# A change to a kernel

A Trainium2 kernel in Tile. Each change is traced through the code before it is run; then its result is given, and at the end why.

## The inputs

From the reference program:

~~~python
D_MODEL = 1024
BATCH = 1
SEQ = 1024
DEPTH = 1
DEC_BATCH = 1
DEC_SEQ = 64
PAST_LEN = 1024
CHUNK = 64
Q_BLOCK = 128
HEAD_DIM = 64
DIFF_HEADS = 4
SB_HEADS = 8
DIFF_WIDTH = DIFF_HEADS * 2 * HEAD_DIM
SB_WIDTH = SB_HEADS * HEAD_DIM
MIX_WIDTH = DIFF_WIDTH + SB_WIDTH
IN_WIDTH = 3 * MIX_WIDTH
D_FF = 4 * D_MODEL
EPS = 1e-6
NEG = -1e30
kernel_name = 'hymba_diff_stickbreaking_streaming_step'
_drawn_inputs = setup_inputs
def setup_inputs(seed: int = 0) -> dict:
    key = jax.random.key(seed)
    ks = jax.random.split(key, 24)
    f32 = jnp.float32
    nrm = lambda k, shape, s: jax.random.normal(k, shape, f32) * s
    gain = lambda k, shape: 1.0 + 0.1 * jax.random.normal(k, shape, f32)
    return {
        'x_prompt': nrm(ks[0], (BATCH, SEQ, D_MODEL), 1.0),
        'x_sample': nrm(ks[1], (DEC_BATCH, DEC_SEQ, D_MODEL), 1.0),
        'c_prompt': nrm(ks[2], (BATCH, D_MODEL), 1.0),
        'c_sample': nrm(ks[3], (DEC_BATCH, D_MODEL), 1.0),
        'cache_diff_k': nrm(ks[4], (DEPTH, DEC_BATCH, PAST_LEN, DIFF_HEADS, 2 * HEAD_DIM), 1.0),
        'cache_diff_v': nrm(ks[5], (DEPTH, DEC_BATCH, PAST_LEN, DIFF_HEADS, 2 * HEAD_DIM), 1.0),
        'cache_sb_k': nrm(ks[6], (DEPTH, DEC_BATCH, PAST_LEN, SB_HEADS, HEAD_DIM), 1.0),
        'cache_sb_v': nrm(ks[7], (DEPTH, DEC_BATCH, PAST_LEN, SB_HEADS, HEAD_DIM), 1.0),
        'w_ada': nrm(ks[8], (DEPTH, D_MODEL, 6 * D_MODEL), 0.2 * D_MODEL ** -0.5),
        'b_ada': nrm(ks[9], (DEPTH, 6 * D_MODEL), 0.02),
        'g_pre_mix': gain(ks[10], (DEPTH, D_MODEL)),
        'g_post_mix': gain(ks[11], (DEPTH, D_MODEL)),
        'w_in': nrm(ks[12], (DEPTH, D_MODEL, IN_WIDTH), D_MODEL ** -0.5),
        'lambda_q1': nrm(ks[13], (DEPTH, HEAD_DIM), 0.1),
        'lambda_k1': nrm(ks[14], (DEPTH, HEAD_DIM), 0.1),
        'lambda_q2': nrm(ks[15], (DEPTH, HEAD_DIM), 0.1),
        'lambda_k2': nrm(ks[16], (DEPTH, HEAD_DIM), 0.1),
        'diff_subln_g': gain(ks[17], (DEPTH, 2 * HEAD_DIM)),
        'w_out': nrm(ks[18], (DEPTH, MIX_WIDTH, D_MODEL), MIX_WIDTH ** -0.5),
        'g_pre_ffn': gain(ks[19], (DEPTH, D_MODEL)),
        'g_post_ffn': gain(ks[20], (DEPTH, D_MODEL)),
        'w_up': nrm(ks[21], (DEPTH, D_MODEL, D_FF), D_MODEL ** -0.5),
        'w_down': nrm(ks[22], (DEPTH, D_FF, D_MODEL), D_FF ** -0.5),
    }
def setup_inputs(seed=0):
    import zlib
    import numpy as np
    out = dict(_drawn_inputs(seed))
    spreads = {}
    factors = {'cache_sb_k': 8.0,
     'cache_sb_v': 5.734,
     'g_post_mix': 4.371,
     'lambda_q1': 8.0,
     'lambda_k1': 8.0,
     'lambda_q2': 8.0,
     'lambda_k2': 8.0,
     'diff_subln_g': 5.767,
     'g_pre_ffn': 3.845,
     'g_post_ffn': 4.733}
    for name, (base, spread) in spreads.items():
        noise = np.random.default_rng([zlib.crc32(name.encode()), seed]).standard_normal(out[name].shape)
        drawn = base * np.exp(spread * noise) if base else spread * noise
        out[name] = __import__('jax').numpy.asarray(drawn.astype(out[name].dtype))
    for name, factor in factors.items():
        out[name] = (out[name] * factor).astype(out[name].dtype)
    return out
~~~

## The kernel

This version passes the check below.

~~~python
from contextlib import ExitStack
from itertools import chain
import numpy as np
import concourse.bass as bass
import concourse.tile as tile
from concourse import mybir
from concourse.masks import make_identity
F32 = mybir.dt.float32
F32R = mybir.dt.float32r
BF16 = mybir.dt.bfloat16
AF = mybir.ActivationFunctionType
ALU = mybir.AluOpType
P = 128
D = 1024
KT = D // P
TP = 1024
TS = 64
PAST = 1024
DFF = 4096
EPS = 1e-6
LAM_INIT = 0.2
BIG = 1e30
GRP = ((0, 384), (384, 384), (768, 320))
NTT = 9
def fr(ap):
    return ap.bitcast(F32)
def build(tc, I, O):
    nc = tc.nc
    ctx = ExitStack()
    sb = ctx.enter_context(tc.tile_pool(name="sb", bufs=1))
    pp = ctx.enter_context(tc.tile_pool(name="pp", bufs=2, space=bass.MemoryType.PSUM))
    dr = ctx.enter_context(tc.tile_pool(name="dr", bufs=1, space=bass.MemoryType.DRAM))
    at = tc.tile_pool(name="at", bufs=1)
    atp = at.__enter__()
    BUFS = dict(h=6, w=6, raw=3, qk=10, v=2, s=11)
    def big(name, tag, shape, dt=F32R):
        return sb.tile(shape, dt, tag=tag, name=name, bufs=BUFS[tag])
    def small(shape, name, tag, dt=F32, bufs=2):
        return sb.tile(shape, dt, tag=tag, name=name, bufs=bufs)
    def brief(shape, name, tag, dt=F32, bufs=2):
        return atp.tile(shape, dt, tag=tag, name=name, bufs=bufs)
    def bank(name, tag):
        return pp.tile([P, 512], F32, tag=tag, name=name)
    load = nc.sync.dma_start
    mm = nc.tensor.matmul
    def split(src, hi, lo, eh=None, el=None):
        (eh or nc.scalar.copy)(hi, src)
        (el or nc.vector).tensor_tensor(lo, src, fr(hi), ALU.subtract)
    def halves(name, n=2):
        return [big(f"{name}_{i}", "s", [P, 512], F32) for i in range(n)]
    ident = sb.tile([P, P], F32, name="ident")
    make_identity(nc, ident)
    mhalf = sb.tile([P, 1], F32, name="mhalf")
    nc.vector.memset(mhalf, -0.5)
    zero = brief([P, P], "zero", "od", bufs=1)
    nc.vector.memset(zero, 0.0)
    def rstd(ss, rows, name, add=EPS, inv=1.0 / D):
        r = small([P, 1], name, "rs", bufs=4)
        nc.gpsimd.tensor_scalar(r[:rows], ss, inv, add, ALU.mult, ALU.add)
        nc.gpsimd.tensor_tensor(r[:rows], r[:rows], mhalf[:rows], ALU.pow)
        return r
    def sumsq(srcs, rows, name, scratch):
        ss = small([P, 2], name, "ss", bufs=4)
        for i, (a, jk) in enumerate(zip(srcs, scratch)):
            nc.scalar.activation(jk[:rows, : a.shape[-1]], a, AF.Square, accum_out=ss[:rows, i : i + 1])
        if len(srcs) == 2:
            nc.gpsimd.tensor_tensor(ss[:rows, 0:1], ss[:rows, 0:1], ss[:rows, 1:2], ALU.add)
        return ss[:rows, 0:1]
    x_p = I["x_prompt"].rearrange("b t d -> (b t) d")
    x_s = I["x_sample"].rearrange("b t d -> (b t) d")
    def x_rows(m):
        return (x_p[m * P : (m + 1) * P, :], P) if m < 8 else (x_s, TS)
    def load_halves(tiles, src, rows):
        for i, t in enumerate(tiles):
            load(t[:rows], src[:, 512 * i : 512 * i + 512])
    def group_tiles(name):
        return [[big(f"{name}{c}{g}", "h", [P, KT, 384]) for c in "hl"] for g in range(3)]
    def load_x(m):
        src, rows = x_rows(m)
        if m < 3:
            xs = halves(f"x{m}")
            load_halves(xs, src, rows)
        else:
            x = big(f"x{m}", "qk" if m < 8 else "v", [P, 1024], F32)
            load(x[:rows], src)
            xs = [x[:, :512], x[:, 512:]]
        return xs
    xn = [load_x(m) for m in range(3)]
    cs = brief([65, P], "cs", "mx", bufs=1)
    colT = sb.tile([P, 24], F32, name="colT")
    colE = brief([P, 24], "colE", "ms", bufs=1)
    for r0, a in (
        (49, I["c_prompt"]), (57, I["c_sample"]), (24, I["g_pre_mix"]), (0, I["g_pre_ffn"]),
        (32, I["b_ada"][:, : 2 * D]), (8, I["b_ada"][:, 3 * D : 5 * D]), (48, I["diff_subln_g"]),
    ):
        load(cs[r0 : r0 + a.shape[1] // P], a.rearrange("o (k p) -> (o k) p", p=P))
    sel = sb.tile([5, 2], F32, name="sel")
    load(sel, I["sel"])
    def norm_rows(xs, rows, name):
        xn = halves("xn" + name)
        r = rstd(sumsq([x[:rows] for x in xs], rows, "ss" + name, xn), rows, "rs" + name)
        for x, y in zip(xs, xn):
            nc.scalar.activation(y[:rows], x[:rows], AF.Copy, scale=r[:rows])
        return xn
    def norm_inplace(xs, m):
        rows = x_rows(m)[1]
        jk = [small([P, 512], f"jk{m}{i}", "ah") for i in range(2)]
        r = rstd(sumsq([x[:rows] for x in xs], rows, f"ssa{m}", jk), rows, f"rsa{m}")
        for x in xs:
            nc.vector.tensor_scalar(x[:rows], x[:rows], r[:rows], None, ALU.mult)
    def rows_T(x, rows, name, tag="tr"):
        ps = bank(f"pt{name}", tag)
        for i in range(4):
            nc.tensor.transpose(ps[:, i * P : i * P + rows], x[:rows, i * P : (i + 1) * P], ident[:rows, :rows])
        return ps.rearrange("p (k c) -> p k c", k=4)[:, :, :rows]
    ps = bank("pcol", "pj")
    nc.tensor.transpose(ps[:, :65], cs, ident[:65, :65])
    cv = ps[:, 49:65].rearrange("p (j k) -> p k j", j=2)
    sc = sb.tile([P, KT, 2], F32, name="sc")
    nc.scalar.activation(sc, cv, AF.Sigmoid)
    nc.vector.tensor_tensor(sc, sc, cv, ALU.mult)
    nc.vector.tensor_copy(colT, ps[:, :24])
    nc.vector.tensor_copy(colE, ps[:, 24:48])
    gsub = sb.tile([P, 1], F32, name="gsub")
    nc.vector.tensor_scalar(gsub, ps[:, 48:49], 1.0 - LAM_INIT, None, ALU.mult)
    sc4 = sb.tile([P, KT, 4], F32R, name="sc4")
    nc.scalar.copy(sc4[:, :, 0:2], sc)
    nc.vector.tensor_tensor(sc4[:, :, 2:4], sc, fr(sc4[:, :, 0:2]), ALU.subtract)
    gD = dr.tile([2, 4, 5, 256], F32, name="gD")
    w_ada = I["w_ada"][0].rearrange("(k p) n -> p k n", p=P)
    def ada_rows(c0, n, name, early=False, late=()):
        ps = bank("pa" + name, "pj")
        w = 1024 // n
        for q in range(KT // w):
            exact = early and q == 3
            raw = big(f"ar{name}{q}", "qk" if early else "raw", [P, w, n], F32)
            load(raw, w_ada[:, w * q : w * q + w, c0 : c0 + n])
            if not exact:
                hi, lo = big(f"ah{name}{q}", "w", [P, w, n]), big(f"al{name}{q}", "w", [P, w, n])
                split(raw, hi, lo)
            if q == 1 and late:
                late.pop()()
            for i in range(w):
                k = w * q + i
                if exact:
                    mm(ps[0:2, :n], lhsT=sc[:, k, :], rhs=raw[:, i, :], start=False, stop=(k == 7))
                else:
                    mm(ps[0:4, :n], lhsT=sc4[:, k, :], rhs=hi[:, i, :], start=(k == 0), stop=False)
                    mm(ps[0:4, :n], lhsT=sc4[:, k, :], rhs=lo[:, i, :], start=False, stop=(k == 7))
                yield n / 1200
        return ps
    def modulation(first, n, cols, name, early=False):
        A = sb.tile([P, KT, 2], F32, name="A" + name)
        B = sb.tile([P, KT, 2], F32, name="B" + name)
        w = n // P
        late = []
        def columns(ps, q, part, c0, nm):
            R = big("R" + nm, "s", [P, 512], F32) if early else brief([5, 256], "R" + nm, "R", bufs=1)
            nc.vector.tensor_copy(R[0:4, :n], ps[0:4, :n])
            ps = bank("pc" + nm, "pj")
            for i in range(w):
                mm(ps[:, 2 * i : 2 * i + 2], lhsT=R[0:4, i * P : (i + 1) * P], rhs=sel[0:4, 0:2], start=True, stop=True)
            col = lambda c: cols[:, c : c + w].unsqueeze(2).broadcast_to([P, w, 2])
            o = (B, A)[part][:, w * q : w * q + w, :]
            nc.vector.tensor_tensor(o, ps[:, 0 : 2 * w].rearrange("p (k j) -> p k j", j=2), col(8 + (c0 - first) // P), ALU.add)
            if part:
                nc.vector.scalar_tensor_tensor(o, o, 1.0, col(w * q), ALU.add, ALU.mult)
        def gen():
            for q in range(D // n):
                for part in range(2):
                    nm = f"{name}{q}{part}"
                    c0 = first + D * part + n * q
                    ps = yield from ada_rows(c0, n, nm, early, late)
                    late.append(lambda a=(ps, q, part, c0, nm): columns(*a))
                    if not early:
                        late.pop()()
            if late:
                late.pop()()
        return A, B, gen()
    def gate_rows(first, name, slot):
        for q in range(4):
            ps = yield from ada_rows(first + 256 * q, 256, f"{name}{q}")
            R = brief([5, 256], f"R{name}{q}", "R", bufs=1)
            load(R[4:5, :], I["b_ada"][:, first + 256 * q : first + 256 * q + 256])
            nc.vector.tensor_copy(R[0:4], ps[0:4, :256])
            load(gD[slot, q], R)
    def gate(gpost, name, slot, tag):
        GG = big("G" + name, tag, [P, 2, 1024], F32)
        for j, rows in ((0, P), (1, TS)):
            load(GG[:rows, j], gpost[0].partition_broadcast(rows))
        for half in range(2):
            R = small([5, 2, 256], f"RG{name}{half}", "al")
            load(R, gD[slot, 2 * half : 2 * half + 2].rearrange("q r c -> r q c"))
            cols = slice(512 * half, 512 * half + 512)
            for j, rows in ((0, P), (1, TS)):
                ps = bank(f"pg{name}{half}{rows}", "pj")
                mm(ps[:rows, :], lhsT=sel[:, j : j + 1].broadcast_to([5, rows]), rhs=R.rearrange("r q c -> r (q c)"), start=True, stop=True)
                nc.vector.tensor_tensor(GG[:rows, j, cols], ps[:rows, :], GG[:rows, j, cols], ALU.mult)
        return GG
    for m in range(3):
        norm_inplace(xn[m], m)
    xp = [[rows_T(xn[m][half], P, f"a{m}{half}", ("tr", "qk", "pv")[m]) for half in range(2)] for m in range(3)]
    A1, B1, ada1 = modulation(0, 512, colE, "m1", True)
    def split_T(x, half, dst, m, rows, el=None):
        g, off = m // 3, (m % 3) * P
        ks = slice(4 * half, 4 * half + 4)
        hi, lo = (a[:, ks, off : off + rows] for a in dst[g])
        split(x[:, :, :rows], hi, lo, el=el)
        if m == 8:
            nc.vector.tensor_tensor(dst[g][0][:, ks, 320:384], x[:, :, :rows], fr(hi), ALU.subtract)
    def modulated(ps, half, m, A, B, dst, name, el=None):
        rows, j = x_rows(m)[1], int(m == 8)
        xt = big(f"xt{name}{half}", "s", [P, 512], F32).rearrange("p (k c) -> p k c", k=4)
        for i in range(4):
            k = 4 * half + i
            o, a, b = xt[:, i, :rows], A[:, k, j : j + 1], B[:, k, j : j + 1]
            if i % 2 == 0:
                nc.vector.tensor_scalar(o, ps[:, i], a, b, ALU.mult, ALU.add)
            else:
                nc.scalar.activation(o, ps[:, i], AF.Identity, bias=b, scale=a)
        split_T(xt, half, dst, m, rows, el)
    def modulated_T(xn, m, A, B, dst, name, el=None):
        for half in range(2):
            modulated(rows_T(xn[half], x_rows(m)[1], f"{name}{half}"), half, m, A, B, dst, name, el)
    hT = group_tiles("h1")
    for n, m in ((19, 0), (4, 1), (4, 2)):
        for _ in range(n):
            next(ada1)
        modulated(xp[m][0], 0, m, A1, B1, hT, f"a{m}")
    for _ in ada1:
        pass
    for m in range(3):
        modulated(xp[m][1], 1, m, A1, B1, hT, f"a{m}")
    lam4 = small([P, 4, 64], "lam4", "ah")
    for i, n in enumerate(("lambda_q1", "lambda_k1", "lambda_q2", "lambda_k2")):
        load(lam4[:, i, :], I[n][0].partition_broadcast(P))
    nlam = sb.tile([P, 1], F32, name="nlam")
    lsum = sb.tile([P, 2], F32, name="lsum")
    for i in range(2):
        nc.vector.tensor_tensor(lam4[:, 2 * i, :], lam4[:, 2 * i, :], lam4[:, 2 * i + 1, :], ALU.mult)
        nc.scalar.activation(lam4[:, 2 * i + 1, :], lam4[:, 2 * i, :], AF.Copy, accum_out=lsum[:, i : i + 1])
    nc.scalar.activation(lsum, lsum, AF.Exp)
    nc.vector.tensor_tensor(nlam, lsum[:, 1:2], lsum[:, 0:1], ALU.subtract)
    nc.vector.tensor_scalar(nlam, nlam, -LAM_INIT, None, ALU.add)
    sgn = sb.tile([P, 1], F32, name="sgn")
    nc.vector.memset(sgn, 1.0)
    nc.vector.tensor_copy(sgn[64:128], nlam[64:128])
    w_in = I["w_in"][0].rearrange("(k p) n -> p k n", p=P)
    mixD = dr.tile([KT, P, TP + TS], F32, name="mixD")
    xD = dr.tile([NTT, P, D], F32, name="xD")
    smD = dr.tile([8, P, 2, TS], F32, name="smD")
    smV = dr.tile([8, TS, P], F32, name="smV")
    bd = atp.tile([P, 2, P], F32R, name="bd")
    for i in range(2):
        nc.scalar.copy(bd[:, i, :], zero)
    def weights(src, shape, name, tags=("w", "w"), el=None):
        raw = big(name + "r", "raw", shape, F32)
        hi, lo = big(name + "h", tags[0], shape), big(name + "l", tags[1], shape)
        load(raw, src)
        split(raw, hi, lo, el=el or nc.gpsimd)
        return hi, lo
    def dense_T(ps, w, act, g, per=1):
        n = GRP[g][1]
        (wh, wl), (hh, hl) = w, act[g]
        for k in range(KT):
            mm(ps[:, :n], lhsT=wh[:, k, :], rhs=hh[:, k, :n], start=(k == 0), stop=False)
            mm(ps[:, :n], lhsT=wh[:, k, :], rhs=hl[:, k, :n], start=False, stop=False)
            mm(ps[:, :n], lhsT=wl[:, k, :], rhs=hh[:, k, :n], start=False, stop=(k == 7))
            yield 3 * n / 2400
    def unit_cols(u):
        return (u * P, 512 + u * P, 1024 + u * P) if u < 4 else tuple(1536 + 512 * i + (u - 4) * P for i in range(3))
    def family(u):
        return (0, u * P) if u < 4 else (1, (u - 4) * P)
    kout, vout = (
        [O[f"{f}_{c}_{w}"].rearrange("l b t h d -> (l b t) (h d)") for w in ("prompt", "sample") for f in ("diff", "sb")]
        for c in "kv"
    )
    def natural(f, u, g, out, name):
        fam, uc = family(u)
        c0, n = GRP[g]
        nt = 3 if g < 2 else 2
        pt = bank("pn" + name, "tr")
        for i in range(nt):
            nc.tensor.transpose(pt[:, i * P : (i + 1) * P], f[:, i * P : (i + 1) * P], ident)
        if g == 2:
            nc.tensor.transpose(pt[:TS, 256:384], f[:, 256:320], ident)
        o = brief([P, 3, P], "o" + name, "vf", bufs=1)
        ptv = pt[:, :384].rearrange("p (t c) -> p t c", t=3)
        nc.vector.tensor_copy(o[:, :nt], ptv[:, :nt])
        load(out[fam][c0 : c0 + nt * P, uc : uc + P].rearrange("(t p) c -> p t c", p=P), o[:, :nt])
        if g == 2:
            nc.vector.tensor_copy(o[:TS, 2], ptv[:TS, 2])
            load(out[2 + fam][:, uc : uc + P], o[:TS, 2])
        return ptv, o
    U = [dict() for _ in range(8)]
    def proj_weights(u, i):
        c = unit_cols(u)[i]
        return weights(w_in[:, :, c : c + P], [P, KT, P], f"w{'qkv'[i]}{u}")
    def proj_q(u, g, wq):
        c0, n = GRP[g]
        qs = -0.125 if u < 4 else 0.125
        if g == 0:
            U[u]["Q"] = [big(f"Q{u}{m}", "qk", [P, TP]) for m in range(2)]
        Q = U[u]["Q"]
        ps = bank(f"pq{u}{g}", "pj")
        yield from dense_T(ps, wq, hT, g)
        w = min(n, TP - c0)
        for m in range(2):
            r, o = slice(64 * m, 64 * m + 64), slice(64 - 64 * m, 128 - 64 * m)
            nc.scalar.mul(Q[m][r, c0 : c0 + w], ps[r, :w], qs)
            nc.vector.scalar_tensor_tensor(Q[m][o, c0 : c0 + w], ps[r, :w], qs, fr(Q[m][r, c0 : c0 + w]), ALU.mult, ALU.subtract)
        if g == 2:
            qsm = brief([P, TS], f"qsm{u}", "ms", bufs=1)
            nc.scalar.mul(qsm, ps[:, 256:320], qs)
            load(smD[u, :, 0, :], qsm)
    def proj_k(u, g, wk):
        c0, n = GRP[g]
        if g == 0:
            U[u]["Kd"] = [big(f"K{u}{m}", "qk", [P, TP]) for m in range(2)]
            U[u]["Kl"] = big(f"Kl{u}", "qk", [P, TP])
        Kd, Kl = U[u]["Kd"], U[u]["Kl"]
        ps = bank(f"pk{u}{g}", "pj")
        yield from dense_T(ps, wk, hT, g)
        w = min(n, TP - c0)
        cols = slice(c0, c0 + w)
        kf = small([P, 384], f"kf{u}{g}", "kf", bufs=2)
        nc.scalar.copy(kf[:, :n], ps[:, :n])
        for m in range(2):
            r, o = slice(64 * m, 64 * m + 64), slice(64 - 64 * m, 128 - 64 * m)
            nc.scalar.copy(Kd[m][r, cols], ps[r, :w])
            nc.scalar.copy(Kd[m][o, cols], ps[r, :w])
            nc.vector.tensor_tensor(Kl[r, cols], ps[r, :w], fr(Kd[m][r, cols]), ALU.subtract)
        if g == 2:
            load(smD[u, :, 1, :], kf[:, 256:320])
        natural(kf, u, g, kout, f"k{u}{g}")
        yield 0.33
    def proj_v(u, g, wv):
        c0, n = GRP[g]
        if g == 0:
            U[u]["V"] = big(f"V{u}", "v", [P, 8, 2, P])
        V = U[u]["V"]
        ps = bank(f"pv{u}{g}", "pj")
        yield from dense_T(ps, wv, hT, g)
        vf = small([P, 384], f"vf{u}{g}", "kf", bufs=2)
        nc.scalar.copy(vf[:, :n], ps[:, :n])
        ptv, o = natural(vf, u, g, vout, f"v{u}{g}")
        if g == 2:
            load(smV[u], o[:TS, 2])
        ms = slice(3 * g, min(3 * g + 3, 8))
        src = ptv[:, : ms.stop - ms.start]
        if u < 4:
            h_, l_ = V[:, ms, 0, :], V[:, ms, 1, :]
        else:
            q4 = V.rearrange("p m a (b d) -> p m (a b) d", b=2)
            h_, l_ = q4[:, ms, 0::3, :], q4[:, ms, 1:3, :]
            src = src.rearrange("p t (a d) -> p t a d", a=2)
        split(src, h_, l_)
        yield 0.33
    PW = {}
    def proj(u, g):
        for i, f in enumerate((proj_q, proj_k, proj_v)):
            if g == 0 and (u, i) not in PW:
                PW[u, i] = proj_weights(u, i)
            for n, c in enumerate(f(u, g, PW[u, i])):
                yield c
                m = 3 * g + 3 + i
                if u == 0 and g < 2 and n in (0, 4):
                    if n == 0:
                        norm_inplace(xn[m], m)
                    else:
                        modulated_T(xn[m], m, A1, B1, hT, f"a{m}", nc.gpsimd)
                    yield 0.4
    def qk(u, m, t, c0, w, name):
        S = U[u]
        ps = bank(name, "qk")
        r, qt = slice(64 * m, 64 * m + 64), slice(P * t, P * t + P)
        mm(ps[:, :w], lhsT=S["Q"][m][:, qt], rhs=S["Kd"][m][:, c0 : c0 + w], start=True, stop=False)
        mm(ps[:, :w], lhsT=S["Q"][m][r, qt], rhs=S["Kl"][r, c0 : c0 + w], start=False, stop=True)
        return ps[:, :w]
    def chunks(W):
        return [(c, min(512, W - c)) for c in range(0, W, 512)]
    def transposed(srcs, name, kr=P):
        pt = bank("pt" + name, "tr")
        for i, a in enumerate(srcs):
            nc.tensor.transpose(pt[:kr, i * P : (i + 1) * P], a, ident)
        n = len(srcs) * P
        ah, al = (small([P, 512], f"{x}{name}", x, F32R, bufs=2) for x in ("ah", "al"))
        split(pt[:kr, :n], ah[:kr, :n], al[:kr, :n])
        return ah, al
    def apply_rows(po, parts, values):
        n = sum(len(p[0]) for p in parts)
        done = 0
        pend = []
        def times(ah, al, blocks, kr):
            nonlocal done
            for i in range(len(blocks)):
                v = values(done)
                mm(po[:, 0:256], lhsT=ah[:kr, i * P : (i + 1) * P], rhs=v.rearrange("p a d -> p (a d)"), start=(done == 0), stop=False, skip_group_check=True)
                mm(po[:, 0:P], lhsT=al[:kr, i * P : (i + 1) * P], rhs=v[:, 0, :], start=False, stop=(done == n - 1), skip_group_check=True)
                done += 1
        for blocks, kr, name, pre in parts:
            if pre:
                pre()
            pend.append((*transposed(blocks, name, kr), blocks, kr))
            yield 0.11 * len(blocks)
            if len(pend) == 2:
                times(*pend.pop(0))
                yield 0.8
        yield 0.1
        while pend:
            times(*pend.pop(0))
            yield 0.8
    tables = {}
    def exp_rows(e, mn, l, name):
        for i, a in enumerate(e):
            nc.scalar.activation(a, a, AF.Exp, bias=mn, scale=-1.0, accum_out=l[:, i : i + 1])
        for i in range(1, len(e)):
            nc.vector.tensor_tensor(l[:, 0:1], l[:, 0:1], l[:, i : i + 1], ALU.add)
    def to_mix(u, od, rows, c0, mx, dst, name):
        pt = bank(f"pm{name}", "tr")
        nc.tensor.transpose(pt[:, :rows], od[:rows], ident[:rows, :rows])
        nc.scalar.activation(mx, pt[:, :rows], AF.Copy, scale=gsub)
    mixes = {}
    class Diff:
        def __init__(self, u, t):
            self.u, self.t, self.name = u, t, f"{u}_{t}"
            self.cost = 0.33 * (t + 1) + 0.8 * (1 + t // 4) + 0.1
        def score(self):
            u, t = self.u, self.t
            if t == 0:
                tables[u] = big(f"T{u}", "raw", [P, 1024], F32)
                load(tables[u], I["dist"][u])
            T = tables[u]
            ch = chunks(P * (t + 1))
            self.e, self.l = [], []
            for m in range(2):
                s = halves(f"s{self.name}{m}", len(ch))
                e = [a[:, :w] for a, (_, w) in zip(s, ch)]
                mn = brief([P, 2], f"mn{self.name}{m}", "mn", bufs=4)
                for c, (c0, w) in enumerate(ch):
                    ps = qk(u, m, t, c0, w, f"pz{self.name}{m}{c}")
                    o = 896 - P * t + c0
                    nc.vector.tensor_tensor_reduce(
                        e[c], ps, T[:, o : o + w], op0=ALU.add, op1=ALU.min,
                        scale=1.0, scalar=(3e38 if c == 0 else mn[:, c - 1 : c]), accum_out=mn[:, c : c + 1])
                    yield 0.43 * w / 512
                l = brief([P, 2], f"l{self.name}{m}", "l", bufs=5)
                exp_rows(e, mn[:, len(ch) - 1 : len(ch)], l, self.name)
                self.e.append(e)
                self.l.append(l[:, 0:1])
            cf = brief([P, 1], f"cf{self.name}", "cf", bufs=3)
            nc.vector.reciprocal(cf, self.l[1])
            nc.vector.scalar_tensor_tensor(cf, self.l[0], nlam, cf, ALU.mult, ALU.mult)
            self.cf = cf
        def apply(self):
            u, t = self.u, self.t
            V = U[u]["V"]
            self.po = po = bank(f"po{self.name}", "pv")
            parts = []
            for c, (c0, w) in enumerate(chunks(P * (t + 1))):
                e0, e1 = self.e[0][c], self.e[1][c]
                def pre(e0=e0, e1=e1):
                    nc.vector.scalar_tensor_tensor(e0, e1, self.cf, e0, ALU.mult, ALU.add)
                parts.append(([e0[:, i : i + P] for i in range(0, w, P)], P, f"{self.name}{c}", pre))
            yield from apply_rows(po, parts, lambda j: V[:, j])
            le = brief([P, 1], f"le{self.name}", "le", bufs=1)
            nc.gpsimd.tensor_scalar(le, self.l[0], self.l[0], EPS, ALU.mult, ALU.mult)
            od = brief([P, P], f"od{self.name}", "od", bufs=1)
            o1 = brief([P, P], f"o1{self.name}", "o1", bufs=1)
            nc.scalar.copy(o1, po[:, P:256])
            nc.vector.tensor_tensor(od, po[:, 0:P], o1, ALU.add)
            r = rstd(sumsq([od], P, f"ssd{self.name}", [o1]), P, f"rsd{self.name}", add=le, inv=1.0 / P)
            nc.gpsimd.tensor_scalar(od, od, r, None, ALU.mult)
            self.od = od
        def finish(self):
            u, t = self.u, self.t
            if t % 2 == 0:
                mixes[u] = brief([P, 256], f"mx{self.name}", "mx", bufs=1)
            mx = mixes[u]
            to_mix(u, self.od, P, t * P, mx[:, (t % 2) * P : (t % 2 + 1) * P], None, self.name)
            if t % 2 == 1:
                load(mixD[u, :, (t - 1) * P : (t + 1) * P], mx)
    def stick(s, kp):
        n = len(s)
        for c in reversed(range(n)):
            w = s[c].shape[-1]
            k = kp[c][:, (1 if c == 0 else 0) : w][:, ::-1]
            nc.vector.tensor_tensor_scan(k, k, k, 1.0 if c == n - 1 else kp[c + 1][:, 0:1], ALU.mult, ALU.bypass)
            nc.vector.tensor_tensor(s[c][:, : w - 1], s[c][:, : w - 1], kp[c][:, 1:w], ALU.mult)
            if c < n - 1:
                nc.gpsimd.tensor_tensor(s[c][:, w - 1 : w], s[c][:, w - 1 : w], kp[c + 1][:, 0:1], ALU.mult)
    def earlier(s, kp, n):
        for a, f in ((s, 0.0), (kp, 1.0)):
            nc.gpsimd.affine_select(a, a, pattern=[[-1, n]], compare_op=ALU.is_gt, fill=f, base=0, channel_multiplier=1)
    class Stick:
        def __init__(self, u, q, hd):
            self.u, self.q, self.hd, self.name = u, q, hd, f"{u}_{q}{hd}"
            self.cost = 0.22 * (4 * q + 3) + 0.43 * (q + 1) + 0.1
        def score(self):
            u, q, hd = self.u, self.q, self.hd
            self.w = []
            for t in (2 * q, 2 * q + 1):
                ch = chunks(P * (t + 1))
                s, kp = ([a[:, :w] for a, (_, w) in zip(halves(f"{x}{self.name}{t}", len(ch)), ch)] for x in "sk")
                for c, (c0, w) in enumerate(ch):
                    ps = qk(u, hd, t, c0, w, f"pz{self.name}{t}{c}")
                    nc.scalar.activation(s[c], ps, AF.Sigmoid)
                    nc.scalar.activation(kp[c], ps, AF.Sigmoid, scale=-1.0)
                    yield 0.43 * w / 512
                earlier(s[-1][:, -P:], kp[-1][:, -P:], P)
                stick(s, kp)
                self.w.append(s)
        def apply(self):
            u, q, hd = self.u, self.q, self.hd
            r, o = slice(64 * hd, 64 * hd + 64), slice(64 - 64 * hd, 128 - 64 * hd)
            V = U[u]["V"]
            po = bank(f"po{self.name}", "pv")
            pend = []
            def times(jp, ah, al):
                for i in range(2):
                    j = 2 * jp + i
                    v = V[:, j, hd, :]
                    lone = j == 2 * q + 1
                    out = po[:, P:256] if lone else po[:, 0:256]
                    cc = slice(256, 384) if lone else slice(256 * i, 256 * i + 256)
                    mm(out, lhsT=v, rhs=ah[:, cc], start=(j == 0), stop=False, skip_group_check=True)
                    mm(out, lhsT=v, rhs=al[:, cc], start=False, stop=lone, skip_group_check=True)
            for jp in range(q + 1):
                blocks = [(j, t) for j in (2 * jp, 2 * jp + 1) for t in range(2) if not (j == 2 * q + 1 and t == 0)]
                src = [self.w[t][j // 4][:, (j % 4) * P : (j % 4 + 1) * P] for j, t in blocks]
                pend.append((jp, *transposed(src, f"{self.name}{jp}")))
                yield 0.11 * len(src)
                if len(pend) == 2:
                    times(*pend.pop(0))
                    yield 0.43
            yield 0.1
            while pend:
                times(*pend.pop(0))
                yield 0.43
            if hd == 0:
                mixes[u] = brief([P, 256], f"mx{self.name}", "mx", bufs=1)
            mx = mixes[u]
            ot = brief([P, 256], f"ot{self.name}", "so2", bufs=1)
            nc.scalar.copy(ot[r], po[o, 0:256])
            nc.vector.tensor_tensor(mx[r], po[r, 0:256], ot[r], ALU.add)
            if hd == 1:
                load(mixD[u, :, 256 * q : 256 * q + 256], mx)
        def finish(self):
            pass
    ck = [I[n].rearrange("l b (t p) h d -> p (l b t) (h d)", p=P) for n in ("cache_diff_k", "cache_sb_k")]
    cvv = [I[n].rearrange("l b (t p) h d -> p (l b t) (h d)", p=P) for n in ("cache_diff_v", "cache_sb_v")]
    SCH = ((0, 512), (512, 512), (1024, 64))
    class Sample:
        def __init__(self, u):
            self.u, self.name, self.cost = u, f"S{u}", 6.3
        def cache(self):
            u = self.u
            fam, uc = family(u)
            kr = big(f"ckr{u}", "raw", [P, 8, P], F32)
            load(kr, ck[fam][:, :, uc : uc + P])
            vr = big(f"cvr{u}", "raw", [P, 8, P], F32)
            load(vr, cvv[fam][:, :, uc : uc + P])
            kn = small([P, 2, TS], f"kn{u}", "kf")
            load(kn, smD[u])
            vn = small([TS, P], f"vn{u}", "kf")
            load(vn, smV[u])
            kh, kl = (big(f"ck{x}{u}", "qk", [P, PAST]) for x in "hl")
            for half in range(2):
                ps = bank(f"pck{u}{half}", "tr")
                for i in range(4):
                    nc.tensor.transpose(ps[:, i * P : (i + 1) * P], kr[:, 4 * half + i, :], ident)
                cols = slice(512 * half, 512 * half + 512)
                split(ps, kh[:, cols], kl[:, cols])
                yield 0.43
            Kn = brief([P, 2, TS], f"Kn{u}", "Kn", F32R, bufs=1)
            split(kn[:, 1, :], Kn[:, 0, :], Kn[:, 1, :])
            for m in range(2):
                r = slice(64 * m, 64 * m + 64)
                split(kn[r, 0, :], bd[r, 0, r], bd[r, 1, r])
            self.keys = [(kh[:, 0:512], kl[:, 0:512]), (kh[:, 512:], kl[:, 512:]), (Kn[:, 0, :], Kn[:, 1, :])]
            Vn = brief([TS, 2, P], f"Vn{u}", "Vn", F32R, bufs=1)
            split(vn, Vn[:, 0, :], Vn[:, 1, :])
            V = []
            for i in range(2):
                v = big(f"cv{u}{i}", "qk", [P, 4, 2, P])
                split(vr[:, 4 * i : 4 * i + 4], v[:, :, 0, :], v[:, :, 1, :], el=nc.gpsimd)
                V.append(v)
            self.V = lambda j: V[j // 4][:, j % 4] if j < 8 else Vn
        def products(self, c):
            w = SCH[c][1]
            ps = bank(f"pz{self.name}{c}", "qk")
            h_, l_ = self.keys[c]
            mm(ps[:, :w], lhsT=bd[:, 0, :], rhs=h_, start=True, stop=False)
            mm(ps[:, :w], lhsT=bd[:, 0, :], rhs=l_, start=False, stop=False)
            mm(ps[:, :w], lhsT=bd[:, 1, :], rhs=h_, start=False, stop=True)
            return ps[:, :w]
        def row(self, n):
            return halves(f"{n}{self.u}") + [brief([P, TS], f"{n}t{self.u}", "stl", bufs=2)]
        def score(self):
            u = self.u
            yield from self.cache()
            if u < 4:
                T = self.row("Ts")
                for a, (c0, w) in zip(T, SCH):
                    load(a, I["dist_s"][u, :, c0 : c0 + w])
                s = self.row("ss")
                mn = brief([P, 3], f"smn{u}", "smn")
                for c in range(3):
                    nc.vector.tensor_tensor_reduce(
                        s[c], self.products(c), T[c], op0=ALU.add, op1=ALU.min,
                        scale=1.0, scalar=(3e38 if c == 0 else mn[:, c - 1 : c]), accum_out=mn[:, c : c + 1])
                    yield 0.65
                l = brief([P, 3], f"sl{u}", "sl", bufs=2)
                exp_rows(s, mn[:, 2:3], l, f"s{u}")
                nc.vector.reciprocal(l[:, 0:1], l[:, 0:1])
                nc.vector.tensor_tensor(l[:, 0:1], l[:, 0:1], sgn, ALU.mult)
                self.l = l[:, 0:1]
            else:
                s, kp = self.row("ss"), self.row("sk")
                for c in range(3):
                    ps = self.products(c)
                    nc.scalar.activation(s[c], ps, AF.Sigmoid)
                    nc.scalar.activation(kp[c], ps, AF.Sigmoid, scale=-1.0)
                    yield 0.65
                for hd in range(2):
                    r = slice(64 * hd, 64 * hd + 64)
                    earlier(s[2][r], kp[2][r], TS)
                stick(s, kp)
            self.s = s
        def apply(self):
            u, s = self.u, self.s
            po = bank(f"po{self.name}", "pv")
            parts = [([s[c][:, i * P : (i + 1) * P] for i in range(4)], P, f"{self.name}{c}", None) for c in range(2)]
            yield from apply_rows(po, parts + [([s[2]], TS, f"{self.name}2", None)], self.V)
            o2 = brief([P, 256], f"so2{u}", "so2", bufs=1)
            od = brief([P, P], f"sod{u}", "od", bufs=1)
            if u < 4:
                nc.vector.tensor_scalar(o2, po[:, 0:256], self.l, None, ALU.mult)
                o3 = brief([P, P], f"so3{u}", "o1", bufs=1)
                nc.vector.tensor_tensor(o3, o2[:, 0:P], o2[:, P:256], ALU.add)
                nc.scalar.copy(od[:TS], o3[64:128])
                nc.vector.tensor_tensor(od[:TS], od[:TS], o3[:TS], ALU.add)
                r = rstd(sumsq([od[:TS]], TS, f"sss{u}", [o3]), TS, f"srs{u}", inv=1.0 / P)
                nc.gpsimd.tensor_scalar(od[:TS], od[:TS], r[:TS], None, ALU.mult)
            else:
                nc.scalar.copy(o2, po[:, 0:256])
                for hd in range(2):
                    r = slice(64 * hd, 64 * hd + 64)
                    nc.vector.tensor_tensor(od[r, 0:64], o2[r, 64 * hd : 64 * hd + 64], o2[r, 128 + 64 * hd : 192 + 64 * hd], ALU.add)
            self.od = od
        def finish(self):
            u = self.u
            ms = brief([P, TS], f"ms{u}", "ms", bufs=1)
            if u < 4:
                to_mix(u, self.od, TS, TP, ms, None, self.name)
            else:
                pt = bank(f"pm{self.name}", "tr")
                nc.tensor.transpose(pt[:64, :P], self.od[:, 0:64], ident)
                nc.scalar.copy(ms[0:64], pt[0:64, 0:64])
                nc.scalar.copy(ms[64:128], pt[0:64, 64:128])
            load(mixD[u, :, TP:], ms)
    def drain(gen):
        for _ in gen:
            pass
    class Filler:
        def __init__(self):
            self.todo, self.debt = [], 0.0
        def add(self, gen, cost, name=None):
            self.todo.append([gen, cost, name])
        def left(self):
            return sum(x[1] for x in self.todo)
        def spend(self, c):
            self.debt += c
            while self.debt > 0 and self.todo:
                x = next(self.todo[0][0], None)
                if x is None:
                    self.todo.pop(0)
                else:
                    self.todo[0][1] -= x
                    self.debt -= x
            if not self.todo:
                self.debt = 0.0
        def cost_to(self, name):
            c = 0.0
            for x in self.todo:
                c += x[1]
                if x[2] == name:
                    return c
            return 0.0
        def until(self, name):
            while any(x[2] == name for x in self.todo):
                drain(self.todo.pop(0)[0])
                self.debt = 0.0
    def merge(a, b):
        a, b = iter(a), iter(b)
        while True:
            x, y = next(a, None), next(b, None)
            if x is None and y is None:
                return
            yield (x or 0.0) + (y or 0.0)
    A2, B2, mod2 = modulation(3 * D, 256, colT, "m2")
    for i in range(3):
        PW[0, i] = proj_weights(0, i)
    xn += [load_x(m) for m in range(3, NTT)]
    fill = Filler()
    sections = []
    for u in range(4):
        sections.append([Diff(u, t) for t in range(8)])
    for u in range(4, 8):
        sections.append([Stick(u, q, hd) for q in range(4) for hd in range(2)])
    for u in range(7):
        if u != 3:
            sections[u + 1].insert(1, Sample(u))
    sections[3].append(Sample(3))
    sections[7].append(Sample(7))
    steps = [st for sec in sections for st in sec]
    need = []
    for u in range(8):
        sec = [st for st in sections[u] if not isinstance(st, Sample)]
        for st, g in zip((sec[0], sec[3], sec[6]) if u < 4 else (sec[0], sec[2], sec[6]), range(3)):
            need.append((steps.index(st), (u, g)))
    cost = [st.cost for st in steps]
    drain(proj(0, 0))
    others = {4: [(gate_rows(2 * D, "r1", 0), 8)], 5: [(mod2, 15)], 6: [(gate_rows(5 * D, "r2", 1), 8)]}
    for u in range(8):
        for g in range(3):
            if u + g:
                fill.add(proj(u, g), 12, (u, g))
        for gen, c in others.get(u, ()):
            fill.add(gen, c)
    drain(steps[0].score())
    prev = None
    for j, st in enumerate(steps):
        nxt = steps[j + 1] if j + 1 < len(steps) else None
        for i, mark in need:
            if i == j + 1:
                fill.until(mark)
        ratio = max([fill.cost_to(mark) / sum(cost[j : i - 1]) for i, mark in need if i > j + 1 and sum(cost[j : i - 1]) > 0] + [0.0])
        for c in merge(st.apply(), nxt.score() if nxt is not None else ()):
            fill.spend(c * ratio)
        if prev is not None:
                prev.finish()
                prev = None
        if prev is not None:
            prev.finish()
        prev = st
    for x in fill.todo:
        drain(x[0])
    prev.finish()
    wo = []
    w_out = I["w_out"][0].rearrange("(k p) n -> p k n", p=P)
    for k in range(KT):
        wo.append(weights(w_out[:, k, :], [P, 1024], f"wo{k}", ("w", "w") if k < 3 else ("qk", "qk")))
    mT = group_tiles("m")
    for g, (c0, n) in enumerate(GRP):
        hi, lo = mT[g]
        for k in range(KT):
            st = big(f"mst{g}{k}", "s", [P, 512], F32)
            load(st[:, :n], mixD[k, :, c0 : c0 + n])
            split(st[:, :n], hi[:, k, :n], lo[:, k, :n])
            if g == 2:
                nc.vector.tensor_tensor(hi[:, k, 320:384], st[:, 256:320], fr(hi[:, k, 256:320]), ALU.subtract)
    GG1 = gate(I["g_post_mix"], "g1", 0, "v")
    def post(name, src2, rows, G, res, out):
        jk = [small([P, 512], f"jk{i}{name}", "ah") for i in range(2)]
        r = rstd(sumsq(src2, rows, "ss" + name, jk), rows, "rs" + name)
        for i in range(2):
            cols = slice(512 * i, 512 * i + 512)
            nc.vector.scalar_tensor_tensor(out[i][:rows], src2[i], r[:rows], G[:rows, cols], ALU.mult, ALU.mult)
            nc.vector.tensor_tensor(out[i][:rows], out[i][:rows], res[i][:rows], ALU.add)
    h2 = [None] * 3
    pend = []
    def tail_T(m, xn):
        g = m // 3
        if h2[g] is None:
            h2[g] = [big(f"h2{c}{g}", "h", [P, KT, 384]) for c in "hl"]
        modulated_T(xn, m, A2, B2, h2, f"b{m}")
    for m in range(NTT):
        g, off = m // 3, (m % 3) * P
        hi, lo = mT[g]
        src, rows = x_rows(m)
        x = halves(f"xr{m}")
        load_halves(x, src, rows)
        pss = []
        for i in range(2):
            ps = bank(f"py{m}{i}", "qk" if i else "pv")
            cols = slice(512 * i, 512 * i + 512)
            for k in range(KT):
                wh, wl = wo[k]
                mm(ps, lhsT=hi[:, k, off : off + P], rhs=wh[:, cols], start=(k == 0), stop=False)
                mm(ps, lhsT=hi[:, k, off : off + P], rhs=wl[:, cols], start=False, stop=(m == 8 and k == 7))
                if m < 8:
                    mm(ps, lhsT=lo[:, k, off : off + P], rhs=wh[:, cols], start=False, stop=(k == 7))
            pss.append(ps)
        if pend:
            tail_T(*pend.pop())
        if m == 8:
            ysm = halves("ysm")
            for i in range(2):
                nc.scalar.copy(ysm[i][:TS], pss[i][64:128, :])
                nc.vector.tensor_tensor(ysm[i][:TS], ysm[i][:TS], pss[i][:TS, :], ALU.add)
            pss = ysm
        xp = halves(f"xp{m}")
        post(f"o{m}", [p[:rows] for p in pss], rows, GG1[:, int(m == 8)], x, xp)
        for i in range(2):
            load(xD[m, :rows, 512 * i : 512 * i + 512], xp[i][:rows])
        pend.append((m, norm_rows(xp, rows, f"b{m}")))
    w_up = I["w_up"][0].rearrange("(k p) n -> p k n", p=P)
    w_dn = I["w_down"][0].rearrange("(j p) n -> p j n", p=P)
    at.__exit__(None, None, None)
    ffp = ctx.enter_context(tc.tile_pool(name="ff", bufs=1))
    acc = [big(f"acc{m}", "qk", [P, 1024], F32) for m in range(NTT)]
    NB = DFF // 256
    def up_tiles(b):
        hid = []
        for g in range(3):
            if g == 2:
                a = big(f"r{b}{g}", "v", [P, 2, 2, 384])
                rh, rl = [a[:, 0, 0], a[:, 0, 1]], [a[:, 1, 0], a[:, 1, 1]]
            else:
                rh = [big(f"rh{b}{g}{i}", "s", [P, 384]) for i in range(2)]
                if g == 0:
                    rl = [big(f"rl{b}{g}{i}", "s", [P, 384]) for i in range(2)]
                else:
                    rl = [small([P, 384], f"rl{b}{g}{i}", ("ah", "al")[i], F32R) for i in range(2)]
            hid.append((rh, rl))
        return hid
    def split_weights(src, shape, name, pool, tag, bufs, el):
        raw = big(name + "r", "raw", shape, F32)
        hi, lo = (pool.tile(shape, F32R, tag=tag, name=name + x, bufs=bufs) for x in "hl")
        load(raw, src)
        split(raw, hi, lo, el=el)
        return hi, lo
    def up_weights(b, i):
        pool, tag, bufs = (sb, "w", BUFS["w"]) if i else (ffp, "w2", 2)
        return split_weights(w_up[:, :, (2 * b + i) * P : (2 * b + i + 1) * P], [P, KT, P], f"wu{b}{i}", pool, tag, bufs, nc.vector)
    def down_weights(b, i, spare=False):
        pool, tag, bufs = (ffp, "w2", 2) if spare else (sb, "w", BUFS["w"])
        return split_weights(w_dn[:, 2 * b + i, :], [P, 1024], f"wd{b}{i}", pool, tag, bufs, nc.vector if i else nc.gpsimd)
    def up(b, i, g, wu, hid):
        n = GRP[g][1]
        rh, rl = hid[g]
        ps = bank(f"pu{b}{g}{i}", "pj")
        drain(dense_T(ps, wu, h2, g))
        sq = small([P, 384], f"sq{b}{g}{i}", "kf")
        nc.scalar.activation(sq[:, :n], ps[:, :n], AF.Relu)
        nc.vector.tensor_tensor(sq[:, :n], sq[:, :n], sq[:, :n], ALU.mult)
        split(sq[:, :n], rh[i][:, :n], rl[i][:, :n])
        if g == 2:
            nc.vector.tensor_tensor(rh[i][:, 320:384], sq[:, 256:320], fr(rh[i][:, 256:320]), ALU.subtract)
    def down(b, m, blocks):
        g, off = m // 3, (m % 3) * P
        terms = [(hid[g][0][j], hid[g][1][j], wd[j]) for hid, wd in blocks for j in range(2)]
        for i in range(2):
            cols = slice(512 * i, 512 * i + 512)
            ps = bank(f"pd{b}{m}{i}", ("pv", "tr", "qk")[(2 * m + i) % 3])
            for j, (rh, rl, (wh, wl)) in enumerate(terms):
                end = j == len(terms) - 1
                mm(ps, lhsT=rh[:, off : off + P], rhs=wh[:, cols], start=(j == 0), stop=False)
                mm(ps, lhsT=rh[:, off : off + P], rhs=wl[:, cols], start=False, stop=(m == 8 and end))
                if m < 8:
                    mm(ps, lhsT=rl[:, off : off + P], rhs=wh[:, cols], start=False, stop=end)
            if b == 0:
                nc.scalar.copy(acc[m][:, cols], ps)
            else:
                nc.vector.tensor_tensor(acc[m][:, cols], ps, acc[m][:, cols], ALU.add)
    y_p = O["y_prompt"].rearrange("b t d -> (b t) d")
    y_s = O["y_sample"].rearrange("b t d -> (b t) d")
    def finish(m, G):
        rows = P if m < 8 else TS
        a = [acc[m][:, :512], acc[m][:, 512:]]
        if m == 8:
            a2 = halves("ya")
            for i in range(2):
                nc.scalar.copy(a2[i][:TS], a[i][64:128])
                nc.vector.tensor_tensor(a[i][:TS], a[i][:TS], a2[i][:TS], ALU.add)
        x = halves(f"xf{m}")
        load_halves(x, xD[m, :rows, :], rows)
        post(f"f{m}", [h[:rows] for h in a], rows, G, x, a)
        load(y_p[m * P : (m + 1) * P, :] if m < 8 else y_s, acc[m][:rows])
    hid = up_tiles(0)
    wus = [up_weights(0, 0), up_weights(0, 1)]
    for g in range(3):
        if g == 2:
            tail_T(*pend.pop())
        for i in range(2):
            up(0, i, g, wus[i], hid)
    for b in range(NB - 1):
        wd = [down_weights(b, i) for i in range(2)]
        nh = up_tiles(b + 1)
        last = b == NB - 2
        for i in range(2):
            wu = up_weights(b + 1, i)
            for g in range(3):
                up(b + 1, i, g, wu, nh)
            if not last:
                for m in range(5 * i, min(9, 5 * i + 5)):
                    down(b, m, [(hid, wd)])
        if last:
            GG2 = gate(I["g_post_ffn"], "g2", 1, "h")
            wd2 = [down_weights(b + 1, i, i == 0) for i in range(2)]
            for m in (8, *range(8)):
                down(b, m, [(hid, wd), (nh, wd2)])
                finish(m, GG2[:, int(m == 8)])
        hid = nh
    ctx.close()
_INS = [
    "x_prompt", "x_sample", "c_prompt", "c_sample", "cache_diff_k", "cache_diff_v", "cache_sb_k", "cache_sb_v",
    "w_ada", "b_ada", "g_pre_mix", "g_post_mix", "w_in", "lambda_q1", "lambda_k1", "lambda_q2", "lambda_k2",
    "diff_subln_g", "w_out", "g_pre_ffn", "g_post_ffn", "w_up", "w_down",
]
_OUTS = [
    ("y_prompt", (1, 1024, 1024)), ("y_sample", (1, 64, 1024)),
    ("diff_k_prompt", (1, 1, 1024, 4, 128)), ("diff_v_prompt", (1, 1, 1024, 4, 128)),
    ("sb_k_prompt", (1, 1, 1024, 8, 64)), ("sb_v_prompt", (1, 1, 1024, 8, 64)),
    ("diff_k_sample", (1, 1, 64, 4, 128)), ("diff_v_sample", (1, 1, 64, 4, 128)),
    ("sb_k_sample", (1, 1, 64, 8, 64)), ("sb_v_sample", (1, 1, 64, 8, 64)),
]
def constants():
    slope = (2.0 ** (-8.0 * np.arange(1, 5) / 4)).astype(np.float32)[:, None, None]
    p = np.arange(P)[:, None]
    c = np.arange(1024)[None, :]
    dist = slope * np.abs(p + 896 - c).astype(np.float32)[None]
    dist = dist + np.where((c - 896) // 64 <= p // 64, 0.0, BIG).astype(np.float32)[None]
    q = PAST + (p % 64)
    k = np.arange(PAST + TS)[None, :]
    dist_s = slope * np.abs(q - k).astype(np.float32)[None]
    sel = np.zeros((5, 2), np.float32)
    sel[[0, 2, 4], 0] = 1
    sel[[1, 3, 4], 1] = 1
    return {"dist": dist.astype(np.float32), "dist_s": dist_s.astype(np.float32), "sel": sel}
def kernel(**inputs):
    import concourse.bacc as bacc
    from concourse.bass_utils import run_bass_kernel_spmd
    nc = bacc.Bacc("TRN2", target_bir_lowering=False, num_devices=1)
    arrays, I, O = {}, {}, {}
    given = {n: np.ascontiguousarray(inputs[n]) for n in _INS}
    given.update(constants())
    for name, a in given.items():
        arrays[f"in_{name}"] = a
        I[name] = nc.dram_tensor(f"in_{name}", a.shape, mybir.dt.from_np(a.dtype), kind="ExternalInput").ap()
    for name, shape in _OUTS:
        O[name] = nc.dram_tensor(f"out_{name}", shape, F32, kind="ExternalOutput").ap()
    with tile.TileContext(nc) as tc:
        build(tc, I, O)
    r = run_bass_kernel_spmd(nc, [arrays], core_ids=[0])
    return tuple(r.results[0][f"out_{n}"] for n, _ in _OUTS)
~~~

## The check

Each version is built for the chip and then run in the instruction-level simulator with its race detector on. The run must end, and the outputs must be finite and agree with the reference within bounds. A version can fail by a data race, a semaphore race, a deadlock, NaN or inf, wrong values, a read of memory that it has not written, or a refusal by the build. The simulator fills memory that was never written with NaN and refuses most reads of bytes that still belong to an earlier tile. Tile gives a tile its slot at its first write; tiles of one tag take their slots in the order in which the code first writes them, while other ready work may be reordered; a deadlock over slots is found when the kernel is built.

## Change 1, to the kernel above

~~~diff
--- before.py
+++ after.py
@@ -721,7 +721,7 @@
             need.append((steps.index(st), (u, g)))
     cost = [st.cost for st in steps]
     drain(proj(0, 0))
-    others = {4: [(gate_rows(2 * D, "r1", 0), 8)], 5: [(mod2, 15)], 6: [(gate_rows(5 * D, "r2", 1), 8)]}
+    others = {4: [(gate_rows(2 * D, "r1", 0), 8)], 5: [(mod2, 15)]}
     for u in range(8):
         for g in range(3):
             if u + g:
~~~

### Trace

1. The diff has one hunk. In `others`, the entry `6: [(gate_rows(5 * D, "r2", 1), 8)]` goes away. The generator `gate_rows(5*D, "r2", 1)` is no longer created. It touches tag "pj" in PSUM, tags "raw", "w" and "R", and the DRAM tile `gD` at slot 1, quarters 0 to 3. Entries 4 and 5 stay.

2. What the removed generator did. `gate_rows` loops `for q in range(4)`. It takes `ps = yield from ada_rows(first + 256*q, 256, ...)`, loads the bias row with `load(R[4:5, :], I["b_ada"]...)`, copies `nc.vector.tensor_copy(R[0:4], ps[0:4, :256])`, and stores with `load(gD[slot, q], R)`. With slot = 1 that writes `gD[1, 0]` through `gD[1, 3]`, each [5, 256]. `gD = dr.tile([2, 4, 5, 256], F32, name="gD")` is a DRAM tile of 2*4*5*256*4 = 40960 bytes, so slot 1 is the upper 20480 bytes.

3. Is there another writer of slot 1? The calls to `gate_rows` are `gate_rows(2 * D, "r1", 0)` in entry 4 and the removed one. `modulation` writes its R to SBUF only and never names `gD`. The only statement that stores to `gD` is `load(gD[slot, q], R)`. After the change nothing writes `gD[1]`.

4. Is there a reader of slot 1? `gate(gpost, name, slot, tag)` runs `load(R, gD[slot, 2 * half : 2 * half + 2].rearrange("q r c -> r q c"))`. The first call is `gate(I["g_post_mix"], "g1", 0, "v")`, slot 0, still written. The second is `GG2 = gate(I["g_post_ffn"], "g2", 1, "h")` inside `if last:`, with b = NB - 2 = 14. It is unconditional on that trip. Half 0 reads `gD[1, 0:2]`, half 1 reads `gD[1, 2:4]`; both were never written.

5. Does the build stop at that read? The tile `gD` as a whole is written first by the slot 0 stores, so it has its allocation before the read, and a dependency tracker finds an earlier accessor of the tile although not of those bytes. A read of an unallocated tile does not arise. The read is in bounds: slot index 1 of 2, quarters up to 4 of 4. The operands of the load are unchanged in shape. No printed line shows a build check for bytes within a tile that lack a writer.

6. What do the bytes hold at run time? The simulator fills unwritten memory with NaN. `gD` is the first tile of pool "dr", `bufs=1`; mixD, xD, smD and smV have their own tags, so no earlier tile is shown to have left data there. The DMA therefore brings NaN into `R`, or the simulator reports the read itself. Following the values: `mm(ps[:rows, :], lhsT=sel[:, j : j + 1].broadcast_to([5, rows]), rhs=R...)` sums five rows, all NaN; `nc.vector.tensor_tensor(GG[:rows, j, cols], ps..., GG..., ALU.mult)` makes GG2 NaN; `post` multiplies by `G[:rows, cols]`, and `load(y_p[...], acc[m][:rows])` stores NaN in every row of both y outputs.

7. Does dropping the filler upset the rest? `fill.add(proj(u, g), 12, (u, g))` for u = 6 is unaffected, and gate_rows had name None. The `need` marks name only (u, g) pairs. `cost_to` for marks (7, g) drops by 8, changing only the ratio. Tags "raw", "w", "pj" and "R" lose allocations in sequence, each taken and consumed within the generator; no later line refers to those tiles. The order of the remaining first writes moves a little as the pacing changes. Could moved pacing cause a slot cycle on "raw" or "w"? `fill.until(mark)` still drains generators whole at each need, and the remaining generators are those of the passing version. Nothing in these lines makes one tile wait on a later one.

8. Do entries 4 and 5 still run to the end? mod2 (A2, B2) sits before `proj(6, 0)` in the list, so it is drained by `until` at the section 6 marks. Slot 0 is likewise done before section 5 needs its own. So the first MLP half, h2 and acc stay finite up to `GG2`.

9. Weighing. One fault is certain on every schedule: `gD[1]` is read by `gate(..., "g2", 1, "h")` with no writer anywhere. Two labels compete for it, the read of unwritten memory and the NaN it becomes. The bytes are in a DRAM tile and the first act on them is a DMA load of never-written memory, which comes before any arithmetic; a checker that only looks at values would see NaN at the matmul or in y. The cause, and the earliest event, is the read of unwritten memory. No race arises, since no write exists to race with. The forecast is that the version fails on the unwritten read in `gate`, with NaN as the alternative name.

Verdict before the run: it reads memory that it has not written, or goes out of bounds (chance of passing: 2 in 100).

### Result

The version produced NaN or inf.

~~~text
NonfiniteError: gD_111 has 2560 nan elements, 100%
~~~

## Trying a fix

Step 4 found this fault, and step 6 the NaN. The message's 2560 elements are 2 quarters times 5 times 256, the size of one half's `gD[slot, 2 * half : 2 * half + 2]` load; 100% fits slot 1 having no writer. The repair must fill slot 1.

~~~diff
--- before.py
+++ after.py
@@ -748,4 +748,5 @@
         drain(x[0])
     prev.finish()
+    drain(gate_rows(5 * D, "r2", 1))
     wo = []
     w_out = I["w_out"][0].rearrange("(k p) n -> p k n", p=P)
~~~

All four quarters of `gD[1]` are stored before `gate` loads them, while the pool behind `brief` is still open, and section 6 stays without the filler entry. The tags "raw", "w", "pj" and "R" are reused with their old shapes, so no space is added. The remaining risk is a slot cycle under the moved pacing, but the generator now runs after all attention work and before the `wo` weights, so that risk is small. Chance of passing: 94 in 100.

The patched version passed the check.

The run confirms that slot 1 was the fault and that the moved call builds and simulates cleanly; no chip run was made. The patch cures it: the four stores take place, and Tile orders them before the loads in `gate`. The generator stays out of `others`, so its work is no longer handed out between the attention steps. Listing it under key 5 or 7 would be another place; neither was tested.

## Why change 1 failed

The check's rule decides the case: memory never written holds NaN, and the simulator objects to the source of the load before the matmul that uses `R`. Before the change, the entry at key 6 protected these lines, since its stores filled slot 1 before `gate` read it.

A chip would be harmed too. By the code, GG2 is g_post_ffn times a sum, chosen by `sel`, of the rows read from those bytes, so the FFN gate would depend on whatever DRAM held, and nothing would make either y output right. That is not run.

The trace in hindsight. The real cause was reached: steps 3 and 4 decided it. The trace ranked the unwritten read above NaN, but the check reported the event as non-finite data.

Step 9 is false in "a checker that only looks at values would see NaN at the matmul or in y": the message names `gD_111` itself, the source of the load.

The counts hold: 40960 bytes for `gD`, b = 14, and a fall of 8 in `cost_to`. The result settles step 5's doubt, since the build let the read through. Step 7 closed the slot-cycle doubt partly by likeness to the passing version; the failing version reached simulation, and the patched version, which has the same shortened `others`, passed. The NaN stores to y in step 6 were not shown by the run.

To carry over. When a change drops a generator from a work list, find every buffer region it alone fills, by slot as well as by tile name, and look for a later read of that region. A write to another slot of the same tile does not cover it.
